# A change to a kernel

A Trainium2 kernel in raw Bass. Each change is traced through the code before it is run; then its result is given, and at the end why.

## The inputs

From the reference program:

~~~python
D_MODEL = 1024
BATCH = 1
SEQ = 512
DEPTH = 1
ATTN_HEADS = 8
HEAD_DIM = 64
ATTN_WIDTH = ATTN_HEADS * HEAD_DIM
CONV_GROUPS = 8
CONV_CH = D_MODEL - ATTN_WIDTH
MIX_WIDTH = ATTN_WIDTH + CONV_CH
IN_COLS = 3 * ATTN_WIDTH + 2 * CONV_CH
CONV_KERNEL = 31
MOBA_BLOCK = 256
MOBA_TOPK = 3
Q_CHUNK = 128
NUM_BUCKETS = 32
MAX_DISTANCE = 128
D_FF = -(-8 * D_MODEL // (3 * 256)) * 256
RMS_EPS = 1e-6
LN_EPS = 1e-5
NEG_INF = -1e30
ATTN_SCALE = HEAD_DIM ** -0.5
DEPTH_2 = 2
ROT_DIM = HEAD_DIM // 4
ROPE_THETA = 500000.0
Q_BLOCK = 128
EPS = 1e-6
FOX_HEADS = D_MODEL // (2 * HEAD_DIM)
FOX_WIDTH = FOX_HEADS * HEAD_DIM
FOX_FGATE_BIAS = 3.0
DIFF_V_DIM = 2 * HEAD_DIM
DIFF_HEADS = D_MODEL // (2 * DIFF_V_DIM)
DIFF_WIDTH = DIFF_HEADS * DIFF_V_DIM
DSA_HEADS = D_MODEL // (2 * HEAD_DIM)
DSA_NOPE = HEAD_DIM - ROT_DIM
DSA_WIDTH = DSA_HEADS * HEAD_DIM
DSA_KV_RANK = 128
IDX_HEADS = 4
IDX_DIM = 64
IDX_TOPK_MAX = 256
SB_HEADS = D_MODEL // (2 * HEAD_DIM)
D_FF_2 = 2816
def setup_inputs(seed=0):
    out = dict(first_inputs(seed))
    for name, value in second_inputs(seed + 1).items():
        if name != "x":
            out[name + "_2"] = value
    return out
def setup_inputs(seed=0):
    import zlib
    import numpy as np
    out = dict(_drawn_inputs(seed))
    spreads = {}
    factors = {'mix_norm_g': 3.44,
     'conv_ln_g': 2.782,
     'ffn_norm_g': 3.068,
     'ffn_norm_2': 2.965,
     'final_norm_2': 8.077,
     'ev_fgate_b_2': 26.624,
     'ev_subln_2': 4.281,
     'od_kv_norm_2': 8.0,
     'ffn_conv_b_2': 2.908}
    for name, (base, spread) in spreads.items():
        noise = np.random.default_rng([zlib.crc32(name.encode()), seed]).standard_normal(out[name].shape)
        drawn = base * np.exp(spread * noise) if base else spread * noise
        out[name] = __import__('jax').numpy.asarray(drawn.astype(out[name].dtype))
    for name, factor in factors.items():
        out[name] = (out[name] * factor).astype(out[name].dtype)
    return out
~~~

## The kernel

This version passes the check below. Parts that the changes do not touch are left out, as marked.

~~~python
from contextlib import ExitStack
import math
import numpy as np
import concourse.bass as bass
from concourse import mybir
F32 = mybir.dt.float32
F32R = mybir.dt.float32r
BF16 = mybir.dt.bfloat16
I32 = mybir.dt.int32
ALU = mybir.AluOpType
ACT = mybir.ActivationFunctionType
AX = mybir.AxisListType
P = 128
S = 512
D = 1024
DC = D // P
HD = 64
# ... lines 18 to 27 left out
SCALE = HD ** -0.5
# ... lines 29 to 43 left out
    _o += 4 if _name.startswith("down") else _k
NSLAB = _n
DOWN_K = (8, 8, 6)
COL = {}
# ... lines 48 to 54 stand in the diff
NCOL = _c
FILLS = [("norm0", 8, 8), ("att1", 8, 4), ("norm1", 8, 8), ("norm3", 8, 8), ("att2", 8, 4),
         ("norm4", 8, 8), ("norm5", 8, 8), ("att3", 8, 0), ("norm6", 8, 8)]
FILL, LOWS = {}, {}
# ... lines 59 to 69 left out
QKV = {"in1": 0, "in2": 6, "in3": 19}
# ... lines 71 to 118 left out
SEMS = (
    "consts", "add0", "pos_in", "bias_in", "rows_out", "bias_out", "fg_out", "nc_in",
    "whi", "wlo", "slab",
    "sq", "sums", "root", "rstd", "u",
    "ahi", "alo", "x",
    "gains", "sq3", "acc", "acc2", "acc3", "afree", "r23_act", "r23_dve", "rtok_mm", "rtok", "evg", "ev",
# ... lines 125 to 131 stand in the diff
    "sc", "taken", "ex", "rc", "pr", "tr", "pt", "pv", "v_shift", "dv",
    "df_e2", "df_sq", "df_sum", "df_ln", "df_root", "oev",
)
def build(nc, weights, vectors, x_in, positions, bias_rows, buckets, uk, uv,
          squares, ramp, out):
    ctx = ExitStack()
    decay_dram = nc.dram_tensor("decay_rows_scratch", (HEADS, S), F32, kind="Internal").ap()
    rows_dram = nc.dram_tensor("bias_rows_scratch", (HEADS, 640), F32, kind="Internal").ap()
    with ctx:
        def sb(name, shape, dt=F32):
            return ctx.enter_context(nc.sbuf_tensor(name, shape, dt))
        sb("to_kilobyte", [P, 224])
        xT = sb("xT", [P, DC, S])
        a_hi = sb("a_hi", [P, DC, S], F32R)
        a_lo = sb("a_lo", [P, DC, S], F32R)
        raw = sb("raw", [P, 2, 2048])
        w_hi = sb("w_hi", [P, 2, 2048], F32R)
        w_lo = sb("w_lo", [P, 2, 2048], F32R)
        tmp = sb("tmp", [P, 6, S])
# ... lines 151 to 163 stand in the diff
        def area(*wanted):
            with ExitStack() as here:
                return [here.enter_context(nc.sbuf_tensor(n, s, d)) for n, s, d in wanted]
# ... lines 167 to 173 left out
        ring2, pT2, qk2, v2, ncb, cq_t = area(
# ... lines 175 to 177 left out
        ring3, pT3, qk3, v3, ckv, v4, wuk, wuv, iwq, score, selm, max8 = area(
# ... lines 179 to 184 left out
        RING = {1: ring1, 2: ring2, 3: ring3}
        PT = {1: pT1, 2: pT2, 3: pT3}
        QK = {1: qk1, 2: qk2, 3: qk3}
# ... lines 188 to 193 stand in the diff
        def lane_rows(lane):
            return slice(HD * lane, HD * lane + HD)
        def lane_ring(u, lane):
            return RING[u.t][:, (2 * u.n + lane) % 8, 0:u.w]
        def lane_scores(u, lane):
            pair = 0 if shared(u) else u.n % 2
            return ps[:, 2 * pair + lane, 0:u.w]
        def shared(u):
            return u.t == 2 and u.n < ALONE or u.t == 3 and u.n < ALONE3
        def evicted(run, i):
# ... lines 204 to 206 left out
            return u if u is not None and u.last and u.kind != "diff" else None
        def lanes_of(u):
            return (0,) if u.kind == "diff" else (0, 1)
        sem = {name: ctx.enter_context(nc.semaphore("s_" + name)) for name in SEMS}
# ... lines 211 to 213 left out
        block = ctx.enter_context(nc.Block())
        def ready_x(k, c):
            return DC * (k - 1) + c + 1
# ... lines 217 to 223 stand in the diff
                sp.dma_start(raw[:, n, :], weights[n]).then_inc(landed[n], 16)
            with sp.Fori(0, NSLAB // 2 - 1) as i:
                for j in range(2):
                    sp.wait_ge(sem["wlo"], i * 2 + (j + 1))
                    sp.dma_start(raw[:, j, :], weights[i * 2 + (j + 2)]).then_inc(landed[j], 16)
            for c in range(DC):
                sp.wait_ge(sem["x"], DC * UPDATE["norm7"] + c + 1)
                sp.dma_start(out[c], xT[:, c, :]).then_inc(s_out, 16)
            sp.wait_ge(s_out, 16 * DC)
        @block.gpsimd
        def _(pool):
            def wait(name, value):
                pool.wait_ge(sem[name], value)
# ... lines 237 to 255 left out
            for c in range(1, 6):
                for squares_in, first, total, name in (("sq", 0, 3, "acc2"), ("sq3", 2, 5, "acc3")):
# ... lines 258 to 261 left out
                    nc.gpsimd.tensor_tensor(tmp[:, total, :], tmp[:, first if c == 1 else total, :],
                                            tmp[:, first + step * (c % 2), :], ALU.add).then_inc(sem[name], 1)
            wait("fg_dve", 4)
            pool.dma_start(decay_dram, fg[:, 2, :]).then_inc(sem["fg_out"], 16)
            wait("fg_out", 16)
            for h in range(HEADS):
                row = bass.AP(tensor=decay_dram.tensor, offset=h * S, ap=[[0, P], [1, S]])
                pool.dma_start(ncb[:, h, :], row).then_inc(sem["nc_in"], 16)
            wait("nc_in", 16 * HEADS)
            wait("cq_ev", 1)
            for u in runs_of(2)[1]:
# ... lines 273 to 275 left out
                for lane in range(2):
                    h = 2 * u.p + lane
                    nc.gpsimd.tensor_scalar(tmp[:, a + lane, 0:u.w], ncb[:, h, 0:u.w],
                                            cq_t[:, u.qt, h:h + 1], None, ALU.add).then_inc(sem["age"], 1)
                wait("age", 2 * u.m + 2)
                own = tmp[:, a:a + 2, u.w - P:u.w]
                nc.gpsimd.tensor_tensor(own, own, tri_b.unsqueeze(1).to_broadcast([P, 2, P]), ALU.add
                                        ).then_inc(sem["dec"], 1)
# ... lines 284 to 288 left out
            wait("qkv", QKV["in3"] + 9)
# ... lines 290 to 293 left out
        def _(pe):
            def wait(name, value):
                pe.wait_ge(sem[name], value)
# ... lines 297 to 334 left out
            def late_sum(k):
                wait("acc", 7 * LATE[k] + 7)
                pe.matmul(ps[:, BT, :], ones, tmp[:, 3, :], start=True, stop=True).then_inc(sem["sums"], 1)
# ... lines 338 to 381 left out
            def token_rows(roots):
                for t in range(QT):
                    m = pe.transpose(ps[:, 6, t * P:(t + 1) * P], roots[:, t * P:(t + 1) * P], ident)
                m.then_inc(sem["rtok_mm"], 1)
            def ffn_down(name, f, k):
# ... lines 387 to 398 left out
                    if p and k == 7:
                        norm_sum(k, 2 * p - 2)
                        norm_sum(k, 2 * p - 1)
# ... lines 402 to 412 stand in the diff
                    wait("taken", 2 * u.n)
                elif u.n >= 2:
                    wait("taken", 2 * (u.n - 1))
                if u.kind == "diff" and u.first:
                    wait("rope", 5 + u.p)
                if u.kind == "fox" and u.first and u.p % 2 == 0:
                    wait("qkv", QKV["in2"] + (9 if u.p == 0 else 12))
                if u.t == 2 and u.n == ALONE:
                    wait("qkv", QKV["in2"] + 13)
                if u.t == 1 and u.n < 2:
                    wait("qkv", 5 + u.n)
                if u.kind == "sb" and u.m == 0:
                    wait("qkv", QKV["in3"] + 10)
                if u.n == ALONE3:
                    wait("qkv", QKV["in3"] + 11)
                if u.kind == "dsa" and u.m == 0:
                    wait("rope", 16)
                for lane in range(2):
# ... lines 431 to 433 left out
                    else:
                        c = 8 if u.kind in ("diff", "sb") else 0
                        qq, kk = QK[u.t][f, c + u.p, q], QK[u.t][f, c + 4 + u.p, 0:u.w]
                    m = pe.matmul(lane_scores(u, lane), qq, kk, start=True, stop=u.kind != "sb")
                    if u.kind != "sb":
                        m.then_inc(sem["sc"], 1)
                if u.kind == "sb":
                    for lane in range(2):
                        pe.matmul(lane_scores(u, lane)[:, u.w - P:u.w], ident_b[:, :], causal[:, 385:513],
                                  start=False, stop=True).then_inc(sem["sc"], 1)
# ... lines 444 to 451 stand in the diff
                    if u.kind == "fox" and u.m == 3 and lane:
                        wait("df_ln", DIFFH)
                    e = lane_ring(u, lane)
                    for b in range(u.qt + 1):
                        m = pe.transpose(ps[:, BT + lane, b * P:(b + 1) * P], e[:, b * P:(b + 1) * P], ident)
                    m.then_inc(sem["tr"], 2 if diff else 1)
            def values(u):
                wait("pt", 2 * u.n + 2)
                if u.first and u.group >= 2:
                    wait("oev", u.group - 1)
                if u.t == 2 and u.first and u.p % 2 == 0:
                    j = {"diff": (6, 7), "fox": (10, 13)}[u.kind][u.p // 2]
                    wait("qkv", QKV["in2"] + j)
                if u.kind == "diff" and u.m == 0:
                    wait("rtok", 1)
                    wait("cq_ev", 1)
                if u.kind == "sb" and u.m == 0:
# ... lines 469 to 485 left out
            def expand_values(t):
                if t == 0:
                    pe.wait_ge(sem["l3_in"], 32)
                    wait("kv_dve", 2)
                    wait("lg_relu", 12)
# ... lines 491 to 501 left out
            def filler(name, j, step):
                n = BASE[name] + j
                if step == 0:
                    wait("wlo", n + 1)
                    wait("qkv", QKV[name] + (j if name == "in2" else j - 1))
# ... lines 507 to 538 left out
            pe.wait_ge(sem["consts"], 32)
            wait("add0", DC - 1)
            pe.matmul(ps[:, BT, :], ones, tmp[:, 3, :], start=True, stop=True).then_inc(sem["sums"], 1)
# ... lines 542 to 567 left out
            pe.matmul(ps[:, 6, 0:2], sq_f[0:HD, 0, :], small[0:HD, 0:2], start=True,
# ... lines 569 to 574 left out
            for bank, tiles in ((BT, (3, 0, 1)), (BT + 1, (5, 2, 4))):
                for k, part in enumerate(tiles):
                    pe.matmul(ps[:, bank, :], ones, tmp[:, part, :], start=k == 0, stop=k == 2
                              ).then_inc(sem["sums"], 1)
            for j in range(1, 6):
                project("in2", j, tokens=j >= 5)
                if j == 4:
                    wait("r23_dve", 2)
                    wait("lam_act", 1)
                    token_rows(r23)
                    wait("fg_dve", 4)
                    for t in range(QT):
# ... lines 587 to 596 stand in the diff
            ffn_down("down2", 1, 5)
            def latent():
                wait("kv_sq", 1)
                wait("rtok", 2)
                pe.matmul(ps[:, 6, :], ones, tmp[:, 2, :], start=True, stop=True).then_inc(sem["kv_sum"], 1)
            def index_logits(b):
                for h in range(IDXH):
                    g = (QT - 1 - b) * IDXH + h
                    if g >= IDXH:
                        wait("lg_relu", g - IDXH + 1)
                    elif h == IDXH - 1:
                        wait("kv_root", 1)
                    f = slice(HD * (h % 2), HD * (h % 2) + HD)
# ... lines 610 to 613 left out
            project("in3", 1)
            wait("rstd", ROOT[5])
            token_rows(tmp[:, 5, :])
            wait("qkv", QKV["in3"] + 1)
# ... lines 618 to 629 stand in the diff
            wait("iw_ev", 1)
            index_logits(3)
            project("in3", 4)
            index_logits(2)
# ... lines 634 to 647 stand in the diff
            expand_keys(0)
            expand_keys(1)
            project("in3", 9)
# ... lines 651 to 657 left out
        def _(act):
            A = nc.scalar
            def wait(name, value):
                act.wait_ge(sem[name], value)
# ... lines 662 to 680 left out
            def root(k):
# ... lines 682 to 685 left out
                A.activation(tmp[:, 5, :], tmp[:, 4, :], ACT.Exp, scale=-0.5).then_inc(sem["rstd"], 1)
# ... lines 687 to 729 left out
            def roots_twice():
# ... lines 731 to 734 left out
                A.activation(tmp[:, 0, :], tmp[:, 4, :], ACT.Exp, scale=-0.5).then_inc(sem["r23_act"], 1)
                A.activation(tmp[:, 1, :], tmp[:, 4, :], ACT.Exp, scale=-1.0).then_inc(sem["r23_act"], 1)
# ... lines 737 to 740 left out
                A.activation(tmp[:, 1, :], tmp[:, 4, :], ACT.Exp, scale=-0.5).then_inc(sem["r23_act"], 1)
# ... lines 742 to 765 left out
            def ffn_conv(name, f):
                cols = COL["ffn2" if f == 1 else "ffn3"]
                with act.Fori(0, FC // 2) as i:
                    act.preload_act_table_set("silu_and_others")
                    for j in range(2):
# ... lines 771 to 774 left out
                        for g in (1, 0):
# ... lines 776 to 783 left out
                            A.activation(tmp[:, 3 + j if g else 2, :], tmp[:, g, :], ACT.Identity,
                                         bias=b, scale=w).then_inc(sem["lin"], 1)
# ... lines 786 to 789 left out
            def exps(u):
                for lane in range(2):
                    slot = (2 * u.n + lane) % 8
                    wait("taken", 2 * u.n + lane + 1)
                    e = lane_ring(u, lane)
                    A.activation(e, e, ACT.Exp, bias=stat[:, slot, 0:1], scale=-1.0,
                                 accum_out=stat[:, slot, 1:2]).then_inc(sem["ex"], 1)
            def sticks(u):
                if u.n >= 4:
                    wait("tr", 2 * (u.n - 4) + 2)
                for lane in range(2):
                    wait("sc", 2 * u.n + lane + 1)
                    A.activation(lane_ring(u, lane), lane_scores(u, lane), ACT.Sigmoid, scale=-1.0
                                 ).then_inc(sem["taken"], 1)
            def move(u):
                if u.n >= 2:
                    wait("pv", u.n - 1)
                if u.kind == "sb" and u.m == 0:
                    wait("dv", 5)
                for lane in lanes_of(u):
                    diff = u.kind == "diff"
# ... lines 811 to 816 stand in the diff
                n, kind = len(run), run[0].kind
                ends = {i: u for i, u in enumerate(run) if u.last}
                for i in range(-AHEAD, n + 6):
                    a = i + AHEAD
                    if a < n:
                        if run[a].kind == "sb":
# ... lines 823 to 827 left out
                    norms = {k: ends[i - k] for k in (2, 4) if i - k in ends and ends[i - k].kind == "diff"}
                    if 4 in norms:
                        u = norms[4]
                        wait("df_sum", u.p + 1)
                        A.activation(tmp[:, 0, :], ps[:, BT + 1, :], ACT.Ln, bias=col("eps"),
                                     scale=1.0 / P).then_inc(sem["df_ln"], 1)
# ... lines 834 to 851 left out
                    if 4 in norms:
                        u = norms[4]
                        wait("df_ln", u.p + 1)
                        A.activation(tmp[:, 0, :], tmp[:, 0, :], ACT.Exp, scale=-0.5).then_inc(sem["df_root"], 1)
# ... lines 856 to 864 left out
            act.wait_ge(sem["consts"], 32)
            split(0)
            root(0)
# ... lines 868 to 874 stand in the diff
                         ).then_inc(sem["rope_act"], 1)
            for j in range(10):
                n, o = BASE["in1"] + j, PAIR["in1"] + j
                if j < 4:
                    wait("slab", n + 1)
                    if j == 0:
                        wait("rope_act", 3)
# ... lines 882 to 886 left out
                if j >= 4:
                    wait("slab", n + 1)
                    bank = ps[:, 2 * (o % 2):2 * (o % 2) + 2, :]
                    if j < 8:
                        A.activation(qk1[:, 2 * (j - 4):2 * (j - 4) + 2, :], bank, ACT.Copy,
                                     scale=SCALE if j < 6 else 1.0).then_inc(sem["qkv"], 1)
                    else:
                        A.copy(v1[:, :, 256 * (j - 8):256 * (j - 7)], bank.rearrange(
                            "p b (t c) -> p (b t) c", c=256)).then_inc(sem["qkv"], 1)
# ... lines 896 to 904 left out
            A.activation(tmp[:, 5, :], tmp[:, 4, :], ACT.Exp, scale=-0.5).then_inc(sem["ln_act"], 1)
            for c in range(4):
                wait("ln_dve", 5 + c)
                A.activation(tmp[:, c, :], cacc[:, c, :], ACT.Silu, bias=col("ln_b", c),
                             scale=col("ln_g", c)).then_inc(sem["ln_act"], 1)
# ... lines 910 to 917 left out
            for j in range(6):
                split(BASE["in2"] + j + 2)
                if j == 0:
                    wait("fg_dve", 1)
                    A.activation(fg[:, 1, :], fg[:, 0, :], ACT.Abs).then_inc(sem["fg_act"], 1)
                    wait("fg_act", 1)
                    A.activation(fg[:, 1, :], fg[:, 1, :], ACT.Exp, scale=-1.0).then_inc(sem["fg_act"], 1)
# ... lines 925 to 930 stand in the diff
            late_down("down2", 5)
            root(5)
# ... lines 933 to 938 stand in the diff
                    wait("qkv", QKV["in3"] + 3)
                    A.activation(tmp[:, 2, :], ckv[:, :], ACT.Square).then_inc(sem["kv_sq"], 1)
                if j == 3:
                    wait("kv_sum", 1)
                    A.activation(tmp[:, 4, :], ps[:, 6, :], ACT.Ln, bias=col("eps"), scale=1.0 / RANK
                                 ).then_inc(sem["kv_root"], 1)
                    wait("kv_root", 1)
                    A.activation(tmp[:, 3, :], tmp[:, 4, :], ACT.Exp, scale=-0.5).then_inc(sem["kv_root"], 1)
                if 3 <= j < 6:
                    b = 6 - j
                    for h in range(IDXH):
# ... lines 950 to 955 left out
                        A.activation(tmp[:, LOGIT_TILE[h], 0:P * (b + 1)], ps[:, LOGIT_BANK[h], 0:P * (b + 1)],
                                     ACT.Relu).then_inc(sem["lg_relu"], 1)
# ... lines 958 to 967 left out
        def _(dve):
            Vv = nc.vector
            def wait(name, value):
                dve.wait_ge(sem[name], value)
# ... lines 972 to 981 left out
            def normed(k, name):
                split(0)
                wait("rstd", ROOT[k])
                for c in range(DC + 1):
                    if c < DC:
                        if c >= 2:
                            wait("alo", LOWS[name] + c - 1)
                        Vv.scalar_tensor_tensor(out=tmp[:, 2 + c % 2, :], in0=xT[:, c, :],
                                                scalar=col("gain", DC * k + c), in1=tmp[:, 5, :],
                                                op0=ALU.mult, op1=ALU.mult).then_inc(sem["u"], 1)
                    if c:
                        low(c - 1, tmp[:, 2 + (c - 1) % 2, :], FILL[name] + c)
            def normed_residual(k):
                wait("rstd", ROOT[k])
                for c in range(DC):
                    Vv.scalar_tensor_tensor(out=xT[:, c, :], in0=xT[:, c, :],
                                            scalar=col("gain", DC * k + c), in1=tmp[:, 5, :],
                                            op0=ALU.mult, op1=ALU.mult).then_inc(sem["x"], 1)
# ... lines 1000 to 1077 left out
            def ffn_conv(name, f):
                cols = COL["ffn2" if f == 1 else "ffn3"]
                with dve.Fori(0, FC // 2) as i:
                    for j in range(2):
# ... lines 1082 to 1090 left out
                        for tap in (1, 0):
                            for g in (1, 0):
# ... lines 1093 to 1098 left out
                                to = tmp[:, 3 + j if g else 2, lag:S]
# ... lines 1100 to 1115 left out
            def taps(count):
                for _ in range(count):
# ... lines 1118 to 1122 left out
                    if j == 0:
                        wait("glu", c + 1)
                        Vv.tensor_scalar(cacc[:, c, :], src, col("conv_w", c * TAPS), col("conv_b", c),
                                         ALU.mult, ALU.add).then_inc(sem["taps"], 1)
                    else:
                        wait("taps", latest[c])
                        Vv.scalar_tensor_tensor(out=cacc[:, c, :], in0=src, scalar=col("conv_w", c * TAPS + j),
                                                in1=cacc[:, c, :], op0=ALU.mult, op1=ALU.add
# ... lines 1131 to 1133 left out
            def move_features(name, j, dst, scale, halves=2, pair=None):
                n, o = BASE[name] + j, PAIR[name] + j
                wait("slab", n + 1)
                bank = 2 * (o % 2 if pair is None else pair)
                rows = (r23[:, :] if name == "in2" else tmp[:, 5, :]).unsqueeze(1).to_broadcast([P, halves, S])
                Vv.scalar_tensor_tensor(out=dst, in0=ps[:, bank:bank + halves, :], scalar=scale, in1=rows,
                                        op0=ALU.mult, op1=ALU.mult).then_inc(sem["qkv"], 1)
            def move_tokens(name, j, v, c0, pair=None):
                n, o = BASE[name] + j, PAIR[name] + j
                wait("slab", n + 1)
                bank = 2 * (o % 2 if pair is None else pair)
                Vv.tensor_tensor(v[:, :, c0:c0 + 256], ps[:, bank:bank + 2, :].rearrange(
                    "p b (t c) -> p (b t) c", c=256), small[:, 8:12].unsqueeze(2).to_broadcast([P, QT, 256]),
# ... lines 1147 to 1155 stand in the diff
                Vv.tensor_tensor(x, x, sc, ALU.add).then_inc(sem["rope"], 1)
            def taken(u):
                if u.n >= 4:
                    wait("tr", 2 * (u.n - 4) + 2)
                if u.kind == "diff" and u.m == 3:
                    wait("rope", 8)
                for lane in range(2):
                    h = 2 * u.p + lane
                    slot = (2 * u.n + lane) % 8
                    dst, src = lane_ring(u, lane), lane_scores(u, lane)
                    wait("sc", 2 * u.n + lane + 1)
                    if u.kind == "moba":
                        mask = bias_t[:, h, 0:u.w][:, ::-1]
                    elif u.kind == "fox":
                        wait("dec", u.m + 1)
                        mask = tmp[:, 2 + (2 * u.m + lane) % 4, 0:u.w]
                    elif u.kind == "diff":
# ... lines 1173 to 1176 left out
                    Vv.tensor_tensor_reduce(out=dst, in0=src, in1=mask, scale=-1.0, scalar=3e38, op0=ALU.add,
                                            op1=ALU.min, accum_out=stat[:, slot, 0:1]).then_inc(sem["taken"], 1)
            def sb_left(u):
                for lane in range(2):
                    wait("taken", 2 * u.n + lane + 1)
                    back = lane_ring(u, lane)[:, ::-1]
                    Vv.tensor_tensor_scan(back, back, back, 1.0, ALU.mult, ALU.bypass).then_inc(sem["pr"], 1)
            def factors(u):
# ... lines 1185 to 1188 left out
                if u.kind != "diff":
                    for lane in range(2):
                        e = lane_ring(u, lane)
                        Vv.tensor_scalar(e, e, stat[:, a + lane, 2:3], None, ALU.mult).then_inc(sem["pr"], 1)
# ... lines 1193 to 1206 left out
            def attend(run, spare=lambda i: None, filled={}):
# ... lines 1208 to 1210 left out
                for i in range(-AHEAD, n + 6):
# ... lines 1212 to 1233 left out
                    if i - 5 in ends and ends[i - 5].kind == "diff":
                        u = ends[i - 5]
                        wait("df_root", u.p + 1)
                        Vv.scalar_tensor_tensor(out=qk2[:, 8 + u.p, :], in0=ps[:, BO + u.group % 2, :],
                                                scalar=small[:, 6:7], in1=tmp[:, 0, :], op0=ALU.mult,
                                                op1=ALU.mult).then_inc(sem["oev"], 1)
# ... lines 1240 to 1249 left out
            dve.wait_ge(sem["consts"], 32)
# ... lines 1251 to 1255 left out
            Vv.tensor_tensor(both[1], both[0], both[1], ALU.mult).then_inc(sem["gains"], 1)
# ... lines 1257 to 1264 left out
            rope_step(Vv.tensor_scalar(ang, pos, col("freq"), None, ALU.mult))
# ... lines 1266 to 1279 left out
            wait("rope_act", 3)
# ... lines 1281 to 1309 left out
            for c in range(4):
                Vv.scalar_tensor_tensor(out=cacc[:, c, :], in0=ps[:, BT, :], scalar=-1.0 / 512,
                                        in1=cacc[:, c, :], op0=ALU.mult, op1=ALU.add).then_inc(sem["ln_dve"], 1)
            wait("ln_act", 6)
            for c in range(4):
                wait("ln_dve", c + 1)
                Vv.tensor_tensor(cacc[:, c, :], cacc[:, c, :], tmp[:, 5, :], ALU.mult).then_inc(sem["ln_dve"], 1)
# ... lines 1317 to 1320 left out
            lam = vec[0:HD, COL["lam"]:COL["lam"] + 4]
            Vv.tensor_tensor(small[0:HD, 0:2], lam[:, 0:2], lam[:, 2:4], ALU.mult).then_inc(sem["lam_dve"], 1)
            late_down("down1", "norm3", 2)
            wait("r23_act", 3)
            Vv.tensor_tensor(tmp[:, 2, :], ps[:, BT + 1, :], tmp[:, 1, :], ALU.mult).then_inc(sem["r23_dve"], 1)
            wait("r23_act", 5)
            Vv.tensor_tensor(r23[:, :], tmp[:, 0, :], tmp[:, 1, :], ALU.mult).then_inc(sem["r23_dve"], 1)
            wait("lam_act", 1)
            Vv.tensor_tensor(small[:, 4:5], small[:, 3:4], small[:, 2:3], ALU.subtract).then_inc(sem["lam_dve"], 1)
            wait("lam_dve", 2)
# ... lines 1331 to 1336 stand in the diff
                    wait("slab", n + 1)
                    wait("r23_dve", 2)
                    Vv.tensor_tensor(fg[:, 0, :], ps[0:HEADS, 2 * (o % 2), :], r23[0:HEADS, :], ALU.mult
                                     ).then_inc(sem["qkv"], 1)
                    wait("qkv", QKV["in2"] + 1)
                    Vv.tensor_scalar(fg[:, 0, :], fg[:, 0, :], vec[0:HEADS, COL["fgate_b"]:COL["fgate_b"] + 1],
                                     None, ALU.add).then_inc(sem["fg_ev"], 1)
                    wait("fg_ev", 1)
                    Vv.tensor_scalar(fg[:, 2, :], fg[:, 0, :], 0.0, None, ALU.min).then_inc(sem["fg_dve"], 1)
# ... lines 1346 to 1350 left out
                for c in range(2 * j - 2, 2 * j) if 1 <= j < 5 else ():
                    Vv.scalar_tensor_tensor(out=xT[:, c, :], in0=xT[:, c, :], scalar=col("gain", DC * 2 + c),
                                            in1=tmp[:, 0, :], op0=ALU.mult, op1=ALU.mult).then_inc(sem["x"], 1)
# ... lines 1354 to 1356 left out
                if j == 1:
                    wait("fg_act", 3)
                    Vv.tensor_tensor(fg[:, 2, :], fg[:, 2, :], fg[:, 1, :], ALU.subtract).then_inc(sem["fg_dve"], 1)
                    wait("fg_dve", 2)
                    Vv.tensor_tensor_scan(fg[:, 1, :], fg[:, 2, :], fg[:, 2, :], 0.0, ALU.add, ALU.bypass
                                          ).then_inc(sem["fg_dve"], 1)
                    wait("fg_dve", 3)
                    Vv.tensor_scalar(fg[:, 2, :], fg[:, 1, :], -1.0, None, ALU.mult).then_inc(sem["fg_dve"], 1)
                if 2 <= j < 6:
                    for r in (2 * (j - 2), 2 * (j - 2) + 1) if j < 5 else ():
                        rope(2, r, 8 + r)
                if j == 5:
                    wait("cq_mm", 1)
                    Vv.tensor_copy(cq_t[:, :, :], ps[:, 7, 0:QT * 8].rearrange("p (t h) -> p t h", h=HEADS)
                                   ).then_inc(sem["cq_ev"], 1)
                    wait("cq_ev", 1)
            attend(UNITS[2], lambda i: rope(2, 8 + i, 16 + i) if i in (-2, -1) else None, FILLED)
            late_phase("out2", "norm4", 4)
# ... lines 1375 to 1380 stand in the diff
            def top_rounds(count):
                def replace(k):
                    b, r = rounds[k]
# ... lines 1384 to 1387 left out
                first, end = done_top[0], min(done_top[0] + count, len(rounds))
                for k in range(first, end):
                    b, r = rounds[k]
                    same = k > first and rounds[k - 1][0] == b
# ... lines 1392 to 1396 left out
                    if k > first and not same:
                        replace(k - 1)
                if end > first:
                    replace(end - 1)
                done_top[0] = end
            def index_scores():
                wait("iw_tr", 1)
                Vv.tensor_scalar(iwq[:, :, :], ps[:, 7, :].rearrange("p (t f) -> p t f", f=P)[:, :, 32:36],
                                 IDXH ** -0.5, None, ALU.mult).then_inc(sem["iw_ev"], 1)
# ... lines 1406 to 1408 left out
            def add_heads(b):
                for h in range(IDXH):
                    g = (QT - 1 - b) * IDXH + h
                    wait("lg_relu", g + 1)
# ... lines 1413 to 1417 left out
            def value_steps():
                wait("v_shift", 32)
                wait("v_mm", 4)
                wait("rope", 16)
# ... lines 1422 to 1427 left out
            for j in range(11):
# ... lines 1429 to 1445 left out
                if j == 1:
# ... lines 1447 to 1450 left out
                    wait("rope", 9)
                    Vv.tensor_scalar(qk3[:, 0, :], qk3[:, 0, :], col("rope_rows"), None, ALU.mult
                                     ).then_inc(sem["kv_dve"], 1)
# ... lines 1454 to 1487 left out
            def latent_masks():
# ... lines 1489 to 1492 left out
                for b in range(3):
                    Vv.tensor_scalar(selm[:, b + 1, 0:P * (b + 2)], score[:, b, 0:P * (b + 2)], TAKEN / 2, NEG,
                                     ALU.is_gt, ALU.mult).then_inc(sem["selm"], 1)
# ... lines 1496 to 1500 left out
def bucket_rows():
    dist = np.arange(640) - 127
    d = np.maximum(dist, 1).astype(np.float64)
    large = 16 + (np.log(d / 16) / math.log(8.0) * 16).astype(np.int64)
    bucket = np.where(dist < 16, dist, np.minimum(large, 31))
# ... lines 1506 to 1518 stand in the diff
    out = []
    for cols in columns:
        cols = np.concatenate([cols, np.full(256 - len(cols), -1)]).astype(np.int64)
        out.append(w[:, cols].reshape(K // P, P, 256).transpose(1, 0, 2))
    return out
def pack_weights(w_in, w_out, w_gate, w_up, w_down, ev_in, ev_out, od_in, od_out, ffn_in, ffn_out):
    r = lambda a, n: np.arange(a, a + n)
    none = lambda n: np.full(n, -1)
    every = [r(256 * j, 256) for j in range(4)]
    res = []
    def down(w):
        for full in slabs(w, every):
            for k0 in (0, 8, 16):
                part = full[:, k0:k0 + 8]
                if part.shape[1] < 8:
                    part = np.concatenate([part, np.zeros((P, 8 - part.shape[1], 256), np.float32)], axis=1)
                res.append(part)
    res += slabs(w_in, [np.concatenate([r(1536 + P * j, P), r(2048 + P * j, P)]) for j in range(4)]
                 + [r(256 * j, 256) for j in range(6)])
    res += slabs(w_out, every)
    both = np.concatenate([w_gate, w_up], axis=1)
    halves = [np.concatenate([r(P * j, P), r(FF + P * j, P)]) for j in range(FC)]
# ... lines 1541 to 1549 left out
    res += slabs(od_in, [
        np.concatenate([r(ckr, 16), none(16), r(ciw, 4), none(28), r(ckr, 16), none(48), r(cik, 64), r(cik, 64)]),
# ... lines 1552 to 1555 left out
    return np.stack(res).reshape(len(res), P, 2048)
def pack_vectors(gains, conv_w, conv_b, ln_g, ln_b, ffn_w, ffn_b, subln, kv_norm, fgate_b, lams):
    v = np.zeros((P, NCOL), np.float32)
    def put(name, a):
        v[:a.shape[0], COL[name]:COL[name] + a.shape[1]] = a
    put("gain", np.concatenate([g.reshape(DC, P).T for g in gains], axis=1))
    put("conv_w", conv_w.T.reshape(4, P, TAPS).transpose(1, 0, 2).reshape(P, 4 * TAPS))
    for name, a in (("conv_b", conv_b), ("ln_g", ln_g), ("ln_b", ln_b)):
        put(name, a.reshape(4, P).T)
    for layer, name in enumerate(("ffn2", "ffn3")):
        both = np.concatenate([ffn_w[layer], ffn_b[layer][None]], axis=0)
        put(name, both.reshape(4, 2, FC, P).transpose(3, 2, 1, 0).reshape(P, FC * 8))
    put("subln", subln.reshape(P, 1))
    put("kv_norm", kv_norm.reshape(P, 1))
    put("fgate_b", fgate_b.reshape(HEADS, 1))
    put("lam", np.stack(lams, axis=1))
    row = np.arange(P) % HD
# ... lines 1573 to 1578 stand in the diff
def kernel(**inputs):
    import concourse.bacc as bacc
    from concourse.bass_utils import run_bass_kernel_spmd
    a = {k: np.asarray(v) for k, v in inputs.items()}
    nc = bacc.Bacc("TRN2", target_bir_lowering=False, num_devices=1)
    bias_rows = np.concatenate([a["rel_bias"], np.full((1, HEADS), NEG, np.float32)], axis=0)
    uk = a["od_w_uk_2"][0].transpose(1, 2, 0)
    uk = np.concatenate([np.zeros((HEADS, 16, RANK), np.float32), uk], axis=1)
# ... lines 1587 to 1613 left out
~~~

## The check

Each version is built for the chip and then run in the instruction-level simulator with its race detector on. The run must end, and the outputs must be finite and agree with the reference within bounds. A version can fail by a data race, a semaphore race, a deadlock, NaN or inf, wrong values, a read of memory that it has not written, or a refusal by the build. The simulator fills memory that was never written with NaN and refuses most reads of bytes that still belong to an earlier tile. The race detector takes semaphore waits and drains, with what follows from them, as order. Queue order serves between TensorE's matmuls and transposes, except in the row-tile case below; on another engine it does not order a compute instruction's write after an earlier compute instruction's read, whatever the distance. It also counts as data races, when nothing orders them, two engines on one PSUM bank and 32-partition quadrant, reads included; two matmuls from different row tiles of one tiling mode into one bank and quadrant; and two Pool instructions in which different Q7 cores both read or both write the same 16 partitions, the cores being counted from each operand's start partition. A wait on an engine's compute instruction covers its earlier compute instructions. Most reads of SBUF or PSUM bytes last written under another tensor's name are refused, padding included.

## Change 1, to the kernel above

~~~diff
--- before.py
+++ after.py
@@ -48,7 +48,7 @@
 _c = 0
 for _name, _k in [("gain", 8 * DC), ("conv_w", 4 * TAPS), ("conv_b", 4), ("ln_g", 4), ("ln_b", 4),
                   ("ffn2", FC * 8), ("ffn3", FC * 8), ("subln", 1), ("kv_norm", 1), ("fgate_b", 1),
-                  ("lam", 4), ("freq", 1), ("rope_rows", 1), ("half_pi", 1), ("eps", 1), ("ln_eps", 1),
+                  ("lam", 4), ("freq", 1), ("rope_rows", 1), ("rot_sign", 1), ("half_pi", 1), ("eps", 1), ("ln_eps", 1),
                   ("one", 1)]:
     COL[_name] = _c
     _c += _k
@@ -125,7 +125,7 @@
     "lin", "fconv", "fstep", "silu", "h", "hhi", "hlo",
     "pad", "glu_g", "glu", "taps", "ln_sum", "ln_act", "ln_dve", "brow_mm", "brow_ev", "masks",
     "rope_dve", "rope_act",
-    "qkv", "rot", "rope_t", "rope_c", "rope", "fg_ev", "fg_act", "fg_dve", "cq_mm", "cq_ev", "age", "dec",
+    "qkv", "partners", "rot", "rope_t", "rope_c", "rope", "fg_ev", "fg_act", "fg_dve", "cq_mm", "cq_ev", "age", "dec",
     "lam_dve", "lam_mm", "lam_act",
     "l3_in", "kv_sq", "kv_sum", "kv_root", "kv_dve", "v_mm", "v_ev", "k_mm", "k_ev", "iw_tr", "iw_ev",
     "lg_mm", "lg_relu", "score", "top8", "topr", "selm",
@@ -151,13 +151,13 @@
         cosT = sb("cosT", [P, S])
         sinT = sb("sinT", [P, S])
         vec = sb("vec", [P, NCOL])
-        sq_f = sb("sq_f", [P, 3, P])
+        sq_f = sb("sq_f", [P, 2, P])
         causal = sb("causal", [P, 520], BF16)
         ident_b = sb("ident_b", [P, P], BF16)
         small = sb("small", [P, 16])
         stat = sb("stat", [P, 8, 4])
-        sb("to_kilobyte2", [P, 208])
-        ones, ident, rotm = sq_f[:, 0, :], sq_f[:, 1, :], sq_f[:, 2, :]
+        sb("to_kilobyte2", [P, 335])
+        ones, ident = sq_f[:, 0, :], sq_f[:, 1, :]
         tri_b = causal[:, 384:512]
         def col(name, i=0):
             return vec[:, COL[name] + i:COL[name] + i + 1]
@@ -188,6 +188,8 @@
         V = {1: v1, 2: v2, 3: v3}
         ps = ctx.enter_context(nc.psum_tensor("ps", [P, 8, 512], F32))
         BX, BT, BO = 3, 4, 6
+        PARTNER = {(t, pair): 6 if (t, pair) == (2, 3) else 2 * (pair % 2)
+                   for t, first in ((2, 0), (3, 4)) for pair in range(first, first + 4)}
         v_plain, v_steps = pT3, (cosT, sinT, wuv)
         KEYS = (1, 2, 3, 0)
         LOGIT_BANK, LOGIT_TILE = (7, 4, 5, 6), (0, 1, 2, 4)
@@ -217,7 +219,7 @@
         @block.sync
         def _(sp):
             sp.dma_start(vec[:, :], vectors).then_inc(sem["consts"], 16)
-            sp.dma_start(sq_f[:, :, :], squares[:, 0:3, :]).then_inc(sem["consts"], 16)
+            sp.dma_start(sq_f[:, :, :], squares[:, :, :]).then_inc(sem["consts"], 16)
             for c in range(0, DC, 2):
                 sp.dma_start(xT[:, c, :], x_in[c]).then_inc(s_x[c], 16)
             for n in range(2):
@@ -402,11 +404,6 @@
                 if k == 7:
                     norm_sum(k, 6)
                     norm_sum(k, 7)
-            def rotate(t, r, chunk):
-                if r >= 2:
-                    wait("rope_t", r - 1)
-                pe.matmul(ps[:, BT + r % 2, :], rotm, QK[t][:, chunk, :], start=True,
-                          stop=True).then_inc(sem["rot"], 1)
             def scores(u):
                 q = slice(u.qt * P, (u.qt + 1) * P)
                 if shared(u):
@@ -444,8 +441,6 @@
             def turn(u):
                 for lane in lanes_of(u):
                     diff = u.kind == "diff"
-                    if diff and u.m == 0:
-                        wait("rope_t", 8)
                     wait("pr", 2 * u.n + (2 if diff else lane + 1))
                     if u.n >= 1:
                         wait("pt", 2 * (u.n - 1) + (2 if diff else lane + 1))
@@ -587,10 +582,6 @@
                         m = pe.transpose(ps[:, 7, t * 8:t * 8 + 8], fg[:, 1, t * P:(t + 1) * P],
                                          sq_f[0:HEADS, 1, 0:HEADS])
                     m.then_inc(sem["cq_mm"], 1)
-                if j >= 2:
-                    for r in (2 * (j - 2), 2 * (j - 2) + 1):
-                        wait("qkv", QKV["in2"] + j)
-                        rotate(2, r, 8 + r)
             attend(UNITS[2], STEPS)
             out_proj("out2", "att2")
             ffn_up("up2", "norm4", 4)
@@ -618,12 +609,7 @@
             for t in range(QT):
                 m = pe.transpose(ps[:, 7, t * P:(t + 1) * P], qk3[:, 0, t * P:(t + 1) * P], ident)
             m.then_inc(sem["iw_tr"], 1)
-            rotate(3, 8, 0)
-            rotate(3, 9, 1)
             project("in3", 2, halves=(0,))
-            wait("qkv", QKV["in3"] + 2)
-            rotate(3, 10, 2)
-            rotate(3, 11, 3)
             project("in3", 3)
             latent()
             wait("rope", 12)
@@ -634,14 +620,9 @@
             project("in3", 5)
             index_logits(1)
             project("in3", 6)
-            wait("lg_relu", 12)
-            rotate(3, 12, 4)
-            rotate(3, 13, 5)
             expand_values(0)
             expand_values(1)
             project("in3", 7, tokens=True)
-            rotate(3, 14, 6)
-            rotate(3, 15, 7)
             expand_values(2)
             expand_values(3)
             project("in3", 8, tokens=True)
@@ -811,6 +792,15 @@
                     wait("tr", 2 * u.n + (2 if diff else lane + 1))
                     A.copy(PT[u.t][:, (2 * u.n + lane) % 4, 0:u.w], ps[:, BT + lane, 0:u.w]
                            ).then_inc(sem["pt"], 2 if diff else 1)
+            def partners(t, pair, chunk):
+                if pair >= 2:
+                    wait("rope", 2 * pair - 2)
+                rows, slot = QK[t][:, chunk:chunk + 2, :], PARTNER[t, pair]
+                to = RING[t][:, slot:slot + 2, :]
+                for base in (0, HD):
+                    for a, b in ((0, 8), (8, 0)):
+                        act.dma_start(to[base + a:base + a + 8, :, :], rows[base + b:base + b + 8, :, :]
+                                      ).then_inc(sem["rot"], 16)
             def out_chunk(u):
                 return (4 if u.kind in ("diff", "sb") else 0) + u.p
             def attend(run, filled={}, spare=lambda i: None):
@@ -868,7 +858,7 @@
             parts("norm0")
             split(1)
             wait("rope_dve", 7)
-            A.activation(sinT[:, :], cosT[:, :], ACT.Sin).then_inc(sem["rope_act"], 1)
+            A.activation(sinT[:, :], cosT[:, :], ACT.Sin, scale=col("rot_sign")).then_inc(sem["rope_act"], 1)
             A.activation(tmp[:, 1, :], cosT[:, :], ACT.Abs).then_inc(sem["rope_act"], 1)
             wait("rope_act", 2)
             A.activation(cosT[:, :], tmp[:, 1, :], ACT.Sin, bias=col("half_pi"), scale=-1.0
@@ -925,6 +915,11 @@
                     wait("fg_act", 2)
                     A.activation(fg[:, 1, :], fg[:, 1, :], ACT.Ln, bias=vec[0:HEADS, COL["one"]:COL["one"] + 1]
                                  ).then_inc(sem["fg_act"], 1)
+                    wait("partners", 1)
+                if j >= 1:
+                    if j < 5:
+                        wait("qkv", QKV["in2"] + j + 1)
+                        partners(2, j - 1, 8 + 2 * (j - 1))
             attend(UNITS[2], FILLED)
             late_phase("out2", 4)
             ffn_conv("up2", 1)
@@ -933,6 +928,14 @@
             for j in range(11):
                 if j < 10:
                     split(BASE["in3"] + j + 2)
+                if j == 0:
+                    wait("partners", 2)
+                if j < 2:
+                    wait("qkv", QKV["in3"] + j + 1)
+                    partners(3, 4 + j, 2 * j)
+                if j in (4, 5):
+                    wait("qkv", QKV["in3"] + j)
+                    partners(3, 2 + j, 2 * j - 4)
                 if j == 9:
                     act.preload_act_table_set("sigmoid_and_others")
                 if j == 2:
@@ -1147,9 +1150,9 @@
                     ALU.mult).then_inc(sem["qkv"], 1)
             def rope(t, r, chunk):
                 x = QK[t][:, chunk, :]
-                sc = RING[t][:, 6 + r % 2 if t == 2 and r >= 6 else r % 2, :]
-                wait("rot", r + 1)
-                Vv.tensor_tensor(sc, ps[:, BT + r % 2, :], sinT[:, :], ALU.mult).then_inc(sem["rope_t"], 1)
+                sc = RING[t][:, PARTNER[t, r // 2] + r % 2, :]
+                wait("rot", 64 * (r // 2 + 1))
+                Vv.tensor_tensor(sc, sc, sinT[:, :], ALU.mult).then_inc(sem["rope_t"], 1)
                 Vv.tensor_tensor(x, x, cosT[:, :], ALU.mult).then_inc(sem["rope_c"], 1)
                 wait("rope_t", r + 1)
                 wait("rope_c", r + 1)
@@ -1331,6 +1334,8 @@
             Vv.tensor_scalar(small[:, 5:6], small[:, 4:5], -LAM_INIT, None, ALU.add)
             Vv.tensor_scalar(small[:, 6:7], col("subln"), 1.0 - LAM_INIT, None, ALU.mult).then_inc(sem["lam_dve"], 1)
             wait("lam_dve", 3)
+            Vv.memset(ring2[:, 0:4, :], 0.0)
+            Vv.memset(ring2[:, 6:8, :], 0.0).then_inc(sem["partners"], 1)
             for j in range(6):
                 n, o = BASE["in2"] + j, PAIR["in2"] + j
                 if j == 0:
@@ -1375,6 +1380,7 @@
             ffn_conv("up2", 1)
             late_down("down2", "norm5", 5)
             wait("rstd", ROOT[5])
+            Vv.memset(ring3[:, 0:4, :], 0.0).then_inc(sem["partners"], 1)
             rounds = sorted((r + (0, 3, 6)[2 - b], 2 - b, b, r) for b in range(3) for r in range(TOPK // 8))
             rounds = [(b, r) for _, _, b, r in rounds]
             done_top, last_of = [0], {}
@@ -1506,13 +1512,7 @@
     bucket = np.where(dist < 0, 32, bucket)
     return (np.arange(33)[:, None] == bucket[None, :]).astype(np.float32)
 def square_tables():
-    i = np.arange(P)
-    rot = np.zeros((P, P), np.float32)
-    for base in (0, 64):
-        for r in range(8):
-            rot[base + 8 + r, base + r] = -1.0
-            rot[base + r, base + 8 + r] = 1.0
-    return np.stack([np.ones((P, P)), np.eye(P), rot], axis=1).astype(np.float32)
+    return np.stack([np.ones((P, P)), np.eye(P)], axis=1).astype(np.float32)
 def slabs(w, columns):
     K = w.shape[0]
     w = np.concatenate([w, np.zeros((K, 1), np.float32)], axis=1)
@@ -1573,6 +1573,7 @@
     inv = (np.float32(500000.0) ** (-np.arange(0, 16, 2, dtype=np.float32) / np.float32(16))).astype(np.float32)
     put("freq", np.where(row < 16, inv[row % 8], 0).astype(np.float32)[:, None])
     put("rope_rows", (row < 16).astype(np.float32)[:, None])
+    put("rot_sign", np.where(row < 8, -1, 1).astype(np.float32)[:, None])
     for name, value in (("half_pi", math.pi / 2), ("eps", EPS), ("ln_eps", LN_EPS), ("one", 1.0)):
         v[:, COL[name]] = value
     return v
~~~

### Trace

1. The diff, hunk by hunk.
- `COL`: adds the column `rot_sign`. `SEMS`: adds `partners`.
- `sq_f`: 3 squares become 2 and `rotm` is dropped. The pad goes from 208 to 335 floats.
- `PARTNER`: ring slots per (t, pair). The sync load takes all of `squares`.
- PE: `rotate` and all its calls go, with the waits on `rope_t` (inside `rotate`, and 8 in `turn`), on `qkv` and on `lg_relu` 12.
- ACT: `partners()` issues 4 DMAs per pair from QK rows into RING slots, each adding 16 to `rot`. It is called at in2 j=1..4 and in3 j=0, 1, 4, 5. `sinT` takes its sign from a scale.
- DVE: `rope` waits `rot` at `64 * (r // 2 + 1)` and multiplies `sc` in place. Ring memsets increment `partners`.
- Host: the rotation table goes and `rot_sign` is put.

2. Space. `vec` gains 4 bytes per partition, `sq_f` loses 128*4 = 512, and the pad gains 127*4 = 508. The sum is 0, so later tensors keep their addresses.

3. Is the sign right? The old table gave out[base+r] = -x[base+8+r] and out[base+8+r] = x[base+r]. The new copies are (a, b) = (0, 8) and (8, 0), with -1 where `row % 64 < 8`. Since sin(-a) = -sin(a), the `scale=col("rot_sign")` operand gives the same product. Cosine still comes from `Abs` of `cosT`, which the Sin instruction only reads. The scale is a [128,1] operand, which ScalarE accepts. The values agree.

4. Who writes partner rows outside the 16 copied per half? `ring2[:, 0:4]` and `ring2[:, 6:8]` are memset on DVE; the increment on the second covers the first. The slots are pair 0: 0-1, pair 1: 2-3, pair 2: 0-1, pair 3: 6-7. All are covered. ACT waits `partners` 1 at j=0, before its first DMA. For t=3, pairs 4..7 use 0, 2, 0, 2, covered by the memset of 0:4 and by `wait("partners", 2)`. The untouched rows stay zero times a finite `sinT`. Initialisation closes under the right names.

5. Slot reuse. Pair 2 waits `rope` 2, so rope(2,0) and rope(2,1) have finished with slots 0-1. Pair 3 waits 4, pair 4 waits 6, pair 5 waits 8, pair 6 waits 10, pair 7 waits 12. Reuse within RING[3] is covered, because slots 0-1 are free at `rope` 10 and slots 2-3 at 12.

6. Deadlock? ACT j=1 waits `qkv` in2+2, which follows slab 1, whose weights were split earlier. DVE j=2 needs `rot` 64 from ACT j=1. ACT j=3 needs `rope` 2 from DVE j=2, and ACT j=4 needs `rope` 4 from DVE j=3. rope(2,6) and rope(2,7) run at i = -2 and -1, after pair 3 was issued. No cycle appears in the printed lines.

7. Does `rot` >= 64 prove that pair 0 has landed? Pair 0 is issued at ACT j=1: four DMAs, total 64. At j=2 ACT waits `qkv` in2+3. Then `partners(2, 1, 10)` starts four more DMAs on the same semaphore. Its only other guard is `if pair >= 2: wait("rope", 2 * pair - 2)`, which skips pair 1. ACT itself never waits on `rot`.

8. Could DVE hold pair 1 back through `qkv`? The in2 j=2 move is in omitted lines, but everything from `if 2 <= j < 6` to the end of the trip is printed and has no move. The move of slab 2 therefore precedes rope(2,0) in the DVE stream. It can raise `qkv` to in2+3 and release pair 1 while DVE then stands at `wait("rot", 64)` with pair 0 in flight. Nothing printed orders pair 0's completion before pair 1's increments.

9. What can those increments do? The Trainium skill's DMA page says two DMAs in flight on one semaphore can satisfy an earlier wait early, and that completion is not FIFO per issuing engine. Each DMA has 8 partitions outermost, so by that page's divisor rule k is 8, and the sequencer posts the other 8 immediately. With all eight issued, 64 arrives at once from those early posts, with no data landed. rope(2,0) could then read zero rows and overwrite x while a copy still reads it. The wait for 64 can be met by different sets of increments: a semaphore race, with a data race behind it.

10. Do later pairs repeat this? Inside `partners`, pair 2 waits only `rope` 2, so it can overlap pair 1, which is read at 128. Pair 3 waits `rope` 4, which leaves pair 2 free to be in flight. In in3, pair 5 waits `rope` 8, which says nothing of pair 4. The fault recurs.

11. Which orders went with the removed PE block? `rotate(3, 8, 0)` stood after the transposes of `qk3[:, 0, ...]` that raise `iw_tr`, so DVE's old wait on `rot` covered those reads. The new `rot` comes from DMAs that wait only for `qkv` in3+1. rope(3,8) and the `rope_rows` product rewrite that chunk. Whether `index_scores`, with `wait("iw_tr", 1)`, runs earlier on DVE stands in omitted lines, so this is a suspicion left open, and later in the run.

12. Other removed waits. The `rope_t` waits guarded PSUM banks BT and BT+1, which rope no longer reads. `lg_relu` 12 is still waited in `expand_values(0)`. `scores` keeps `wait("rope", 5 + u.p)`. These close.

13. Weighing. The `rot` threshold in in2 comes first: it rests on the printed guard that skips pair 1 and on the omitted move having to precede rope. The `iw_tr` order is later and partly hidden. The forecast is a semaphore race at `wait("rot", 64)`; a data race on the same bytes is the nearest alternative.

Verdict before the run: it fails with a semaphore race (chance of passing: 17 in 100).

### Result

The version failed with a semaphore race.

~~~text
SemaphoreRace: DVE (I-9423) waits for semaphore $152 s_rot >= 64, which can be met by Activation (I-7408) (incremented it to 16), Activation (I-7409) (incremented it to 32), Activation (I-7410) (incremented it to 48), Activation (I-7411) (incremented it to 64) and also by Activation (I-7410) (incremented it to 48), Activation (I-7411) (incremented it to 64), Activation (I-7416) (incremented it to 80), Activation (I-7417) (incremented it to 96): on hardware the wait may pass after either.
~~~

## Trying a fix

Steps 7 to 10 found it: I-7408 to I-7411 are pair 0's copies, and I-7416 and I-7417 belong to pair 1. ACT must wait for all earlier `rot` counts before each new pair. For step 11's suspicion, a wait on `iw_tr` is also added before rope(3,8).

~~~diff
--- before.py
+++ after.py
@@ -794,4 +794,6 @@
                            ).then_inc(sem["pt"], 2 if diff else 1)
             def partners(t, pair, chunk):
+                if pair >= 1:
+                    wait("rot", 64 * pair)
                 if pair >= 2:
                     wait("rope", 2 * pair - 2)
@@ -1152,4 +1154,6 @@
                 x = QK[t][:, chunk, :]
                 sc = RING[t][:, PARTNER[t, r // 2] + r % 2, :]
+                if r == 8:
+                    wait("iw_tr", 1)
                 wait("rot", 64 * (r // 2 + 1))
                 Vv.tensor_tensor(sc, sc, sinT[:, :], ALU.mult).then_inc(sem["rope_t"], 1)
~~~

Pair p starts only after `rot` reaches 64 * p, so its increments follow everything that DVE's wait for 64 * p counts. Those copies were already issued, so the ACT wait adds no cycle. The old first in3 rotation stood behind the `iw_tr` transposes, so waiting for them at r == 8 adds none either. The remaining risk is a left-out order: a reader of bytes under the new ring memsets, or an ACT wait on `qkv` inside in3. Chance of passing: 77 in 100.

The patched version passed the check.

The run confirms that the patched version passes the check; it was not run on a chip. The wait for `64 * pair` cures the fault and serves pairs 1 to 7, since `partners` holds every increment of `rot`. It gives up the overlap of neighbouring pairs' copies and holds ACT meanwhile. It is one cure and not the only one, although the text before the run says that ACT must wait so: a semaphore of its own for each pair would also keep one pair's increments out of another's wait. The `iw_tr` wait was not run alone, so the run does not prove it necessary; whether DVE waited already rests on left-out lines.

## Why change 1 failed

For a wait for at least a count, a further increment is safe if it is ordered after the wait, or after the increments that the wait counted. Pair 1's copies were ordered after neither. The message names the mixture, and the Trainium skill's DMA page warns that two DMAs in flight on one semaphore can let an earlier wait pass early.

Before the change `rot` counted matmuls, one increment each, which complete in program order.

The result on a chip could be wrong: by the page's divisor rule 8 partitions give k = 8, so eight issued DMAs post 8*8 = 64 without waiting for any data.

The trace in hindsight. The forecast was right, and by the real cause, which steps 7 and 9 found. Step 8 rested on the left-out in2 move, placed before `rope` by elimination; the reported mixture agrees with it. Step 10's recurrence was not run on its own; the patched version orders each pair after the one before it. Step 11 is wrong that pair 4's DMAs wait only for `qkv` in3+1: ACT also waits for `partners` 2 and, inside `partners`, for `rope` 6, as steps 4 and 5 say. Neither wait covers the `iw_tr` transposes, so the doubt stood, and it rested on left-out lines. The patched version adds that wait, so its pass does not show whether the order was missing. What steps 3 to 6 and 12 closed stands in the patched version too.

To carry over. When several groups of DMAs are counted on one semaphore, check that no later group can be issued before the earlier group has landed or the wait on it has passed. A guard that starts at the third group leaves the first two in flight together.
